# A change to a kernel

A Trainium2 kernel in Tile. Each change is traced through the code before it is run; then its result is given, and at the end why.

## The inputs

From the reference program:

~~~python
D_MODEL = 1024
BATCH = 1
SEQ = 1024
DEPTH = 1
CHUNK = 64
N_META = 16
D_MIX = D_MODEL
D_ATTN = D_MIX // 2
HEAD_DIM = 64
N_HEADS = D_ATTN // HEAD_DIM
D_POOL = D_MIX - D_ATTN
POOL_WINDOWS = (2, 4, 8, 16)
N_POOL_GROUPS = len(POOL_WINDOWS)
POOL_GROUP_DIM = D_POOL // N_POOL_GROUPS
D_IN = 3 * D_ATTN + N_HEADS + D_POOL
D_FF = ((8 * D_MODEL + 3 * 256 - 1) // (3 * 256)) * 256
Q_BLOCK = 128
EPS = 1e-6
kernel_name = "hymba_fox_poolformer_block"
_drawn_inputs = setup_inputs
def setup_inputs(seed: int = 0) -> dict:
    key = jax.random.key(seed)
    ks = jax.random.split(key, 16)
    x = jax.random.normal(ks[0], (BATCH, SEQ, D_MODEL), jnp.float32)
    meta_tokens = jax.random.normal(ks[1], (N_META, D_MODEL), jnp.float32)
    norm1_w = 1.0 + 0.05 * jax.random.normal(ks[2], (DEPTH, D_MODEL), jnp.float32)
    w_in = jax.random.normal(ks[3], (DEPTH, D_MODEL, D_IN), jnp.float32) * D_MODEL ** -0.5
    w_in = w_in.at[:, :, 3 * D_ATTN:3 * D_ATTN + N_HEADS].multiply(0.1)
    b_fgate = 2.0 + 2.0 * jax.random.uniform(ks[4], (DEPTH, N_HEADS), jnp.float32)
    q_norm_w = 1.0 + 0.05 * jax.random.normal(ks[5], (DEPTH, HEAD_DIM), jnp.float32)
    k_norm_w = 1.0 + 0.05 * jax.random.normal(ks[6], (DEPTH, HEAD_DIM), jnp.float32)
    w_pool = jax.random.normal(ks[7], (DEPTH, N_POOL_GROUPS, POOL_GROUP_DIM, POOL_GROUP_DIM),
                               jnp.float32) * POOL_GROUP_DIM ** -0.5
    pool_scale = 1.0 + 0.1 * jax.random.normal(ks[8], (DEPTH, D_POOL), jnp.float32)
    w_out = jax.random.normal(ks[9], (DEPTH, D_MIX, D_MODEL), jnp.float32) * D_MIX ** -0.5
    norm2_w = 1.0 + 0.05 * jax.random.normal(ks[10], (DEPTH, D_MODEL), jnp.float32)
    w_gate = jax.random.normal(ks[11], (DEPTH, D_MODEL, D_FF), jnp.float32) * D_MODEL ** -0.5
    w_up = jax.random.normal(ks[12], (DEPTH, D_MODEL, D_FF), jnp.float32) * D_MODEL ** -0.5
    w_down = jax.random.normal(ks[13], (DEPTH, D_FF, D_MODEL), jnp.float32) * D_FF ** -0.5
    return {"x": x, "meta_tokens": meta_tokens, "norm1_w": norm1_w, "w_in": w_in,
            "b_fgate": b_fgate, "q_norm_w": q_norm_w, "k_norm_w": k_norm_w,
            "w_pool": w_pool, "pool_scale": pool_scale, "w_out": w_out,
            "norm2_w": norm2_w, "w_gate": w_gate, "w_up": w_up, "w_down": w_down}
def setup_inputs(seed=0):
    import zlib
    import numpy as np
    out = dict(_drawn_inputs(seed))
    spreads = {}
    factors = {'q_norm_w': 6.835, 'k_norm_w': 6.639}
    for name, (base, spread) in spreads.items():
        noise = np.random.default_rng([zlib.crc32(name.encode()), seed]).standard_normal(out[name].shape)
        drawn = base * np.exp(spread * noise) if base else spread * noise
        out[name] = __import__('jax').numpy.asarray(drawn.astype(out[name].dtype))
    for name, factor in factors.items():
        out[name] = (out[name] * factor).astype(out[name].dtype)
    return out
~~~

## The kernel

This version passes the check below. Parts that the changes do not touch are left out, as marked.

~~~python
from contextlib import ExitStack
import concourse.bass as bass
import concourse.tile as tile
from concourse import mybir
from concourse._compat import with_exitstack
FT = mybir.dt.float32
FR = mybir.dt.float32r
AF = mybir.ActivationFunctionType
OP = mybir.AluOpType
AX = mybir.AxisListType
D = 1024
KT = D // 128
META = 16
SEQ = 1024
L = META + SEQ
NH = 8
HD = 64
NP = NH // 2
FF = 2816
NF = FF // 128
ST = 9
EPS = 1e-6
BIG = 1e30
CH3 = ((0, 348), (348, 346), (694, 346))
CHQ = ((16, 512), (528, 512))
PRE = 0
VC, VK = 768, 6
RA, LW = 10, 4
NB = (3, 6)
CW, KW, SW, W1 = 2, 2, 3, 3
TL = (2, 3)
NKEEP = 16
LL, LS = 4, 2
LA = 3
MAXN = {0: (2, 0, 0), 1: (0, 2, 2, 2, 2, 2, 2)}
SUBV = 2
MID = 1
AGE = 2
FILL = [0] * 8 + [14 / 40] * 8
@with_exitstack
def block_kernel(ctx, tc, hT, n1w, w_f, w_v, w_u, w_qk, b_f, qnw, knw, w_pool, pscale, w_out, n2w, w_g, w_up, w_d, outT):
    nc = tc.nc
    U = ctx.enter_context(tc.tile_pool(name="U", bufs=1))
    DR = ctx.enter_context(tc.tile_pool(name="DR", bufs=1, space=bass.MemoryType.DRAM))
    PSP = ctx.enter_context(tc.tile_pool(name="PSP", bufs=8, space=bass.MemoryType.PSUM))
    ctx.enter_context(tc.manual_schedule())
    NU, NHS, NAUX = 40, 12, 3
    cnt = [0]
    def nm(s):
        cnt[0] += 1
        return f"{s}_{cnt[0]}"
    def ut(cols, dt=FT, s="u"):
        return U.tile([128, cols], dt, tag="u", bufs=NU, padded_shape=None, name=nm(s))
    def hs(cols, dt=FT, s="h"):
        return U.tile([128, cols], dt, tag="hs", bufs=NHS, name=nm(s))
    def ps(s="ps"):
        return PSP.tile([128, 512], FT, tag="ps", name=nm(s))
    def const(shape, dt, s):
        return U.tile(shape, dt, name=s, bufs=1)
    def f(ap):
        return ap.bitcast(FT)
    mm = nc.tensor.matmul
    V, A, G = nc.vector, nc.scalar, nc.gpsimd
    def table(i):
        A.add_instruction(mybir.InstLoadActFuncSet(name=nc.get_next_instruction_name(), engine=mybir.EngineType.Activation,
                                                   act_func_set_id=i, ins=[], outs=[]))
    onesf = const([128, 128], FT, "onesf")
    G.memset(onesf, 1.0)
    identf = hs(128, FT, "identf")
    G.affine_select(identf, onesf, pattern=[[1, 128]], compare_op=OP.is_equal, fill=0.0, base=0, channel_multiplier=-1)
    ident = const([128, 128], FR, "ident")
    V.tensor_copy(ident, identf)
    ones = const([128, 128], FR, "ones")
    V.tensor_copy(ones, onesf)
    tri = const([128, 128], FT, "tri")
    G.affine_select(tri, onesf, pattern=[[1, 128]], compare_op=OP.is_ge, fill=0.0, base=0, channel_multiplier=-1)
    bones = const([128, 128], FR, "bones")
    G.memset(f(bones), 0.0)
    for i in range(2):
        V.tensor_copy(bones[64 * i:64 * i + 64, 64 * i:64 * i + 64], onesf[64 * i:64 * i + 64, 0:64])
    maskA = const([128, 128], FR, "maskA")
    maskf = hs(128, FT, "maskf")
    G.memset(maskf, 0.0)
    G.affine_select(maskf, maskf, pattern=[[1, 128]], compare_op=OP.is_ge, fill=-BIG, base=0, channel_multiplier=-1)
    V.tensor_copy(maskA, maskf)
    maskB = const([128, 512], FT, "maskB")
    G.memset(maskB, 0.0)
    G.affine_select(maskB[:, 384:], maskB[:, 384:], pattern=[[-1, 128]], compare_op=OP.is_ge, fill=-BIG, base=0, channel_multiplier=1)
    sel = const([16, 8], FT, "sel")
    V.tensor_copy(sel, onesf[:16, :8])
    G.affine_select(sel, sel, pattern=[[1, 8]], compare_op=OP.is_equal, fill=0.0, base=0, channel_multiplier=-1)
    sel2 = hs(8, FT, "sel2")
    G.affine_select(sel2[:16], onesf[:16, :8], pattern=[[1, 8]], compare_op=OP.is_equal, fill=0.0, base=8, channel_multiplier=-1)
    V.tensor_add(sel, sel, sel2[:16])
    n1 = const([128, KT], FT, "n1")
    n2 = const([128, KT], FT, "n2")
    qw = const([128, 1], FT, "qw")
    kw = const([128, 1], FT, "kw")
    psc = const([128, 4], FT, "psc")
    bfg = const([128, NH], FT, "bfg")
    nc.sync.dma_start(n1, n1w)
    def split_w(stage, cols, mk, he, le):
        h, l = mk(cols, FR, "wh"), mk(cols, FR, "wl")
        if he is A:
            A.activation(h, stage, AF.Copy)
        else:
            he.tensor_copy(h, stage)
        le.tensor_tensor(l, stage, f(h), op=OP.subtract)
        return h, l
    def load(src, cols, mk, eng=None):
        t = mk(cols, FT, "wst")
        (eng or nc.sync).dma_start(t, src)
        return t
    def aux(cols, dt=FT, s="ax"):
        return U.tile([128, cols], dt, tag="aux", bufs=NAUX, name=nm(s))
    def rsqrt_newton(g, t, tmp, e1=None):
        (e1 or V).tensor_tensor(tmp, t, g, op=OP.mult)
        V.scalar_tensor_tensor(tmp, tmp, -0.5, g, op0=OP.mult, op1=OP.mult)
        V.scalar_tensor_tensor(g, tmp, 1.5, g, op0=OP.add, op1=OP.mult)
    table(6)
    xh, xl = [], []
    sqacc = None
    wfs = const([128, KT, 16], FR, "wfs")
    fg_ps = [ps("fg") for _ in CH3]
    k0_ps = [ps("k0") for _ in CH3]
    wv = []
    def prep_v(i):
        s = load(w_v[:, 2 * i:2 * i + 2, :].rearrange("p k f -> p (k f)"), 1024, aux)
        h, l = ut(1024, FR, "wh"), ut(1024, FR, "wl")
        A.activation(h[:, :VC], s[:, :VC], AF.Copy)
        if VC < 1024:
            V.tensor_copy(h[:, VC:], s[:, VC:])
        V.tensor_tensor(l, s, f(h), op=OP.subtract)
        wv.append((h, l))
    wk0s = aux(1024, FT, "wk0s")
    wk0 = w_qk[1].rearrange("p k f -> p (k f)")
    wk0h, wk0l = ut(1024, FR, "wh"), ut(1024, FR, "wl")
    def wk0_split(W):
        A.activation(wk0h[:, W], wk0s[:, W], AF.Copy)
        V.tensor_tensor(wk0l[:, W], wk0s[:, W], f(wk0h)[:, W], op=OP.subtract)
    A.dma_start(wk0s[:, :128], wk0[:, :128])
    A.dma_start(wk0s[:, 128:], wk0[:, 128:])
    wf = hs(KT * 8, FT, "wf")
    A.dma_start(wf, w_f.rearrange("p k f -> p (k f)"))
    for k in range(KT):
        xs = ut(L, FT, "xs")
        if k == 0:
            for o, n in CH3:
                nc.sync.dma_start(xs[:, o:o + n], hT[:, 0, o:o + n])
        else:
            nc.sync.dma_start(xs, hT[:, k, :])
        if k == 0:
            wk0_split(slice(0, 128))
            wf3 = wf.rearrange("p (k f) -> p k f", k=KT)
        h, l = ut(L, FR, "xh"), ut(L, FR, "xl")
        for o, n in CH3 if k == 0 else [(0, L)]:
            A.activation(h[:, o:o + n], xs[:, o:o + n], AF.Copy, scale=n1[:, k:k + 1])
            V.scalar_tensor_tensor(l[:, o:o + n], xs[:, o:o + n], n1[:, k:k + 1], f(h)[:, o:o + n], op0=OP.mult, op1=OP.subtract)
            if k == 0 and o == 0:
                V.tensor_copy(wfs[:, :, 0:8], wf3)
                V.tensor_tensor(wfs[:, :, 8:16], wf3, f(wfs)[:, :, 0:8], op=OP.subtract)
        xh.append(h)
        xl.append(l)
        if k == 0:
            wk0_split(slice(128, 1024))
            sqacc = ut(L, FT, "sqacc")
            A.activation(sqacc, xs, AF.Square)
        else:
            sq = ut(L, FT, "sq")
            A.activation(sq, xs, AF.Square)
            G.tensor_tensor(sqacc, sqacc, sq, op=OP.add)
        s0, s1 = k == 0, k == KT - 1
        W = slice(128 * k, 128 * k + 128)
# ... lines 174 to 180 left out
        if k == 3:
            for t, src in ((n2, n2w), (psc, pscale), (bfg, bass.AP(tensor=b_f.tensor, offset=b_f.offset, ap=[[0, 128], [1, NH]]))):
                A.dma_start(t, src)
            for t, src in ((qw, qnw), (kw, knw)):
                for i in range(2):
                    A.dma_start(t[64 * i:64 * i + 64], src)
        if k >= VK:
            prep_v(k - VK)
    V.tensor_scalar(kw, kw, 8.0, None, op0=OP.mult)
# ... lines 190 to 192 left out
    for c, (o, n) in enumerate(CH3):
        A.activation(fgT[:16, o:o + n], fg_ps[c][:16, :n], AF.Copy)
    v32 = [ut(1024, FT, "v32") for _ in range(5)]
    rcol = const([128, ST], FT, "rcol")
    def v_mm(j):
        sz = min(128, L - 128 * j)
        T = slice(128 * j, 128 * j + sz)
        p = ps("v")
        for k in range(KT):
            vh, vl = wv[k // 2]
            W = slice(512 * (k % 2), 512 * (k % 2) + 512)
            mm(p[:sz], xh[k][:, T], vh[:, W], start=k == 0, stop=False)
            mm(p[:sz], xh[k][:, T], vl[:, W], start=False, stop=False)
            mm(p[:sz], xl[k][:, T], vh[:, W], start=False, stop=k == KT - 1)
        return p
    def v_evac(j, p):
        sz = min(128, L - 128 * j)
        A.activation(v32[j // 2][:sz, 512 * (j % 2):512 * (j % 2) + 512], p[:sz], AF.Copy, scale=rcol[:sz, j:j + 1])
    vp = v_mm(0)
    acch, accl = split_w(sqacc, L, ut, A, V)
# ... lines 213 to 216 left out
        sz = min(128, L - 128 * j)
# ... lines 218 to 225 left out
    A.activation(rcol, qcol, AF.Ln)
    A.activation(rcol, rcol, AF.Exp, scale=-0.5)
    rsqrt_newton(rcol, qcol, rtmp)
    for c, (o, n) in enumerate(CH3):
# ... lines 230 to 235 left out
    def qk_evac(p, n, cols, w, out):
        h, l, s = hs(n, FR, "sqh"), hs(n, FR, "sql"), hs(n, FT, "sq")
        A.activation(h, p[:, :n], AF.Square)
        A.activation(s, p[:, :n], AF.Square)
        V.tensor_tensor(l, s, f(h), op=OP.subtract)
        def rest():
# ... lines 242 to 246 left out
            A.activation(g, t, AF.Ln)
            A.activation(g, g, AF.Exp, scale=-0.5)
            G.tensor_tensor(s2, t, g, op=OP.mult)
            def last():
                V.scalar_tensor_tensor(s2, s2, -0.5, g, op0=OP.mult, op1=OP.mult)
                V.scalar_tensor_tensor(g, s2, 1.5, g, op0=OP.add, op1=OP.mult)
                V.scalar_tensor_tensor(out, p[:, :n], w, g, op0=OP.mult, op1=OP.mult)
            later.append(last)
        later.append(rest)
    def run_later(now):
        for g in now:
            g()
# ... lines 259 to 266 left out
    KAT = []
    def gates():
# ... lines 269 to 275 left out
        pz3 = pz[:, :72].rearrange("p (j h) -> p j h", h=8)
        V.tensor_tensor(z3[:, 0:8], pz3[:, 0:8], rcol[:, 0:8, None].to_broadcast([128, 8, 8]), op=OP.mult)
        V.tensor_tensor(z3[:16, 8:9], pz3[:16, 8:9], rcol[:16, 8:9, None].to_broadcast([16, 1, 8]), op=OP.mult)
        V.tensor_tensor(z3, z3, bfg[:, None, :].to_broadcast([128, ST, 8]), op=OP.add)
        mn, d = hs(72, FT, "mn"), hs(72, FT, "d")
        V.tensor_scalar(mn, z, 0.0, None, op0=OP.min)
        V.scalar_tensor_tensor(d, mn, 2.0, z, op0=OP.mult, op1=OP.subtract)
        A.activation(d, d, AF.Exp)
        table(5)
        A.activation(d, d, AF.Ln, bias=1.0)
        table(6)
        lf = hs(72, FT, "lf")
        V.tensor_tensor(lf, mn, d, op=OP.subtract)
        yield
        pl, pt = ps("cl"), ps("ct")
        mm(pl[:, :72], tri, lf, start=True, stop=True)
        mm(pt[:, :72], onesf, lf, start=True, stop=True)
        tot, pre = hs(72, FT, "tot"), hs(72, FT, "pre")
        A.activation(tot, pt[:, :72], AF.Copy)
        V.memset(pre[:, 0:8], 0.0)
        for j in range(1, ST):
# ... lines 297 to 299 left out
        c3 = cum.rearrange("p (j h) -> p j h", h=8)
        KAT.append(ut(L, FR, "kat"))
        kaf = hs(32 * ST, FR, "ka")
        ka4 = kaf.rearrange("p (j h e) -> p j h e", h=8, e=4)
        V.tensor_copy(ka4[:, :, :, 2:4], onesf[:, None, 0:16].to_broadcast([128, ST, 16]).rearrange("p j (h e) -> p j h e", e=2))
        V.tensor_scalar(ka4[:, :, :, 0:1], c3[:, :, :, None], -1.0, None, op0=OP.mult)
        V.scalar_tensor_tensor(ka4[:, :, :, 1:2], c3[:, :, :, None], -1.0, f(ka4)[:, :, :, 0:1], op0=OP.mult, op1=OP.subtract)
        yield
        pk = None
        for j in range(ST):
# ... lines 310 to 312 left out
            o = 128 * (j % 4)
            nc.tensor.transpose(pk.bitcast(FR)[:32, o:o + sz], kaf[:sz, 32 * j:32 * j + 32], ident[:sz, :sz])
            if j % 4 == 3 or j == ST - 1:
                A.activation(KAT[0][:32, 512 * (j // 4):512 * (j // 4) + o + sz], pk[:32, :o + sz], AF.Copy)
        yield
    order = [("q", 0)] + [(c, i) for i in range(1, NP - 1) for c in "kq"]
    order += [("u", g) for g in (3, 2, 1, 0)] + [("k", NP - 1), ("q", NP - 1)]
    staged = []
    def load_w(x):
        c, i = order[x]
        return load((w_u[i] if c == "u" else w_qk[2 * i + (c == "k")]).rearrange("p k f -> p (k f)"), 1024, aux)
    gt = gates()
    for j in range(2, ST):
# ... lines 326 to 330 left out
        if j == 2:
            A.activation(rb, qrow, AF.Ln)
            A.activation(rb, rb, AF.Exp, scale=-0.5)
            rtm = ut(L, FT, "rtm")
            rsqrt_newton(rb, qrow, rtm)
# ... lines 336 to 340 left out
    def proj_mm(w, o, n):
        wh, wl = w
        p = ps("pj")
        for k in range(KT):
            W = slice(128 * k, 128 * k + 128)
            mm(p[:, :n], wh[:, W], xh[k][:, o:o + n], start=k == 0, stop=False)
            mm(p[:, :n], wl[:, W], xh[k][:, o:o + n], start=False, stop=False)
            mm(p[:, :n], wh[:, W], xl[k][:, o:o + n], start=False, stop=k == KT - 1)
        return p
    pooled, late_u, psplit = [None] * 4, [], {}
    def pool(g, u):
        src = u
        for i in range(g + 1):
            w = 1 << i
            lo = 2 * w - 1
            dst = ut(L, FT, "uw")
            G.tensor_tensor(dst[:, lo:], src[:, lo:], src[:, lo - w:L - w], op=OP.add)
            src = dst
        pooled[g] = u[:, META:]
        def last():
            V.scalar_tensor_tensor(pooled[g], src[:, META:], 1.0 / (2 << g), pooled[g], op0=OP.mult, op1=OP.subtract)
        late_u.append(last)
    v_evac(ST - 1, vp)
    for x, (c, i) in enumerate(order):
        if x + 2 < len(order):
            staged.append(load_w(x + 2))
        if c == "u":
            t = ut(L, FT, "u")
        else:
            t = ut(L if c == "k" else SEQ, FT, c + "32")
            (k32 if c == "k" else q32)[i] = t
        if x + 1 == len(order):
            now, later[:] = later[:], []
# ... lines 374 to 377 left out
            for k in range(KT):
                W = slice(128 * k, 128 * k + 128)
# ... lines 380 to 393 left out
            break
        for o, n in CHQ if c == "q" else CH3:
            p = proj_mm(wcur, o, n)
            if o < 512 and n + o < 600 and x + 1 < len(order):
                wnext = split_w(staged.pop(0), 1024, ut, A, V)
            now, later[:] = later[:], []
            if o > 512 and late_u:
                late_u.pop(0)()
            if c == "u":
                V.tensor_tensor(t[:, o:o + n], p[:, :n], rb[:, o:o + n], op=OP.mult)
            else:
                a = o - META if c == "q" else o
                qk_evac(p, n, slice(o, o + n), kw if c == "k" else qw, t[:, a:a + n])
            run_later(now)
        if c == "u":
            pool(i, t)
        wcur = wnext
    mixp = [None] * 4
    def pool_map(g):
        ph, pl = psplit[g]
        h, l = ut(SEQ, FR, "mph"), ut(SEQ, FR, "mpl")
        W = slice(128 * g, 128 * g + 128)
        for b in range(2):
            S = slice(512 * b, 512 * b + 512)
            p = ps("pm")
            mm(p, wph[:, W], ph[:, S], start=True, stop=False)
            mm(p, wpl[:, W], ph[:, S], start=False, stop=False)
            mm(p, wph[:, W], pl[:, S], start=False, stop=True)
            A.activation(h[:, S], p, AF.Copy, scale=psc[:, g:g + 1])
            V.scalar_tensor_tensor(l[:, S], p, psc[:, g:g + 1], f(h)[:, S], op0=OP.mult, op1=OP.subtract)
        mixp[g] = (h, l)
    h2 = [None] * KT
    mixa = []
    def out_mm(mix, w, half):
        p = ps("o")
        S = slice(512 * half, 512 * half + 512)
        n = len(mix)
        for k in reversed(range(n)):
            h, l = mix[k]
            W = slice(128 * k, 128 * k + 128)
            mm(p, w[0][:, W], h[:, S], start=k == n - 1, stop=False)
            mm(p, w[1][:, W], h[:, S], start=False, stop=False)
            mm(p, w[0][:, W], l[:, S], start=False, stop=k == 0)
        return p
    fill_q = []
    split_done = []
    jobs = []
    def out_load(x):
        mix_of, ks, m, first = jobs[x]
        n = 128 * sum(k1 - k0 for k0, k1 in ks)
        s, o = (hs if n <= 512 else aux)(n, FT, "wos"), 0
        for k0, k1 in ks:
            nc.sync.dma_start(s[:, o:o + 128 * (k1 - k0)], w_out[m, :, k0:k1, :].rearrange("p k f -> p (k f)"))
            o += 128 * (k1 - k0)
        return s
    def h_load(x):
        if x < len(jobs) and jobs[x][3] and h2[jobs[x][2]] is None:
            h2[jobs[x][2]] = ut(SEQ, FT, "h2")
            nc.sync.dma_start(h2[jobs[x][2]], hT[:, jobs[x][2], META:])
    def out_split(s):
        n = s.shape[1]
        if n > 512:
            return split_w(s, n, aux, A, G)
        t = aux(2 * n, FR, "wo")
        h, l = t[:, :n], t[:, n:]
        A.activation(h, s, AF.Copy)
        G.tensor_tensor(l, s, f(h), op=OP.subtract)
        return h, l
    wo = {}
    def fill(n):
        while n and fill_q and fill_q[0][0] <= len(split_done):
            fill_q.pop(0)[1]()
            n -= 1
    def out_job(x, b, p=None):
        mix_of, ks, m, first = jobs[x]
        if b == 0:
            if x not in wo:
                wo[x] = out_split(out_load(x))
            for y in (x + 1, x + 2):
                if y < len(jobs) and y not in wo:
                    wo[y] = out_load(y)
            h_load(x)
            h_load(x + 1)
        p = out_mm(mix_of(), wo[x], b) if p is None else p
        S = slice(512 * b, 512 * b + 512)
        V.tensor_tensor(h2[m][:, S], p, h2[m][:, S], op=OP.add)
        if b == 1:
            wo.pop(x)
        elif x + 1 < len(jobs):
            wo[x + 1] = out_split(wo[x + 1])
    def out_fill(need, mix_of, ks, ms, first):
        for m in ms:
            x = len(jobs)
            jobs.append((mix_of, ks, m, first))
            fill_q.extend([(need, lambda x=x: out_job(x, 0)), (need, lambda x=x: out_job(x, 1))])
    vhb = []
    for i in range(2):
        vhb.append([ut(192 * nj, FR, "vh").rearrange("p (j c) -> p j c", c=192) for nj in (5, 4)])
        for t, nj in zip(vhb[i], (5, 4)):
            V.tensor_copy(t[:, :, 64:128], onesf[:, None, 0:64].to_broadcast([128, nj, 64]))
    Mc = [const([128, 4, 68], FR, f"Mc{i}") for i in range(2)]
    for t in Mc:
        G.memset(f(t), 0.0)
        V.tensor_copy(t[:, :, 64:66], onesf[:, 0:8].rearrange("p (a e) -> p a e", e=2))
    heads = {}
    SE = V
    def stack(h):
        q, k = q32[h // 2], k32[h // 2]
        dma = nc.sync.dma_start
        T, B = slice(0, 64), slice(64, 128)
        R, O = (T, B) if h % 2 == 0 else (B, T)
        t = []
        def start():
            t.extend([ut(SEQ, FR, "Q1"), ut(SEQ, FR, "Q2"), ut(L, FR, "K1"), ut(L, FR, "K2")])
            dma(f(t[1])[64:66], f(KAT[0])[4 * h + 2:4 * h + 4, :SEQ])
            dma(f(t[3])[64:68], f(KAT[0])[4 * h:4 * h + 4])
        def kc(o, n):
            C = slice(o, o + n)
            A.activation(t[2][R, C], k[R, C], AF.Copy)
            dma(f(t[3])[T, C], f(t[2])[R, C])
            if h % 2:
                dma(f(t[2])[T, C], f(t[2])[B, C])
        def qc(o, n):
            C = slice(o, o + n)
            A.activation(t[0][R, C], q[R, C], AF.Copy)
            dma(f(t[0])[O, C], f(t[0])[R, C])
        def ql(o, n):
            C = slice(o, o + n)
            SE.tensor_tensor(t[1][T, C], q[R, C], f(t[0])[R, C], op=OP.subtract)
        def kl(o, n):
            C = slice(o, o + n)
            SE.tensor_tensor(t[2][B, C], k[R, C], f(t[2])[R, C], op=OP.subtract)
            if o:
                heads[h] = tuple(t)
        bg.extend([start, lambda: kc(0, 520), lambda: kc(520, 520), lambda: qc(0, 512), lambda: qc(512, 512),
                   lambda: ql(0, 512), lambda: kl(0, 520), lambda: ql(512, 512), lambda: kl(520, 520)])
    def vsplit(h):
        for j, a, e in ((0, 0, 2), (2, 0, 2), (4, 0, 1), (5, 1, 2), (6, 0, 2), (8, 0, 1)):
            def piece(j=j, a=a, e=e):
                sz = min(128, L - 128 * j)
                src = v32[j // 2].rearrange("p (a c) -> p a c", c=512)[:sz, a:e, 64 * h:64 * h + 64]
                t, J = vhb[h % 2][j // 5], slice(j % 5, j % 5 + e - a)
                A.activation(t[:sz, J, 0:64], src, AF.Copy)
                G.tensor_tensor(t[:sz, J, 128:192], src, f(t)[:sz, J, 0:64], op=OP.subtract)
            bg.append(piece)
    bg = []
    def background(n):
        while n and bg:
            bg.pop(0)()
            n -= 1
    mparts = {}
    def mx_steps(h, b):
        Q1, Q2, K1, K2 = heads[h]
        mp = U.tile([128, 4, 3], FT, tag="mp", bufs=3, name=nm("mp"))
        mparts[h, b] = mp
        V.memset(mp, -3e38)
        steps = []
        for a in range(4):
            i = 4 * b + a
            T = slice(128 * i, 128 * i + 128)
            Ls = META + 128 * (i + 1)
            nch = -(-Ls // 512)
            sizes = {1: [Ls], 2: [Ls // 2] * 2, 3: [348, 346, 346]}[nch]
            o = 0
            for c, n in enumerate(sizes):
                def step(T=T, o=o, n=n, a=a, c=c, last=c == nch - 1):
                    p = ps("s")
                    mm(p[:, :n], Q1[:, T], K1[:, o:o + n], start=True, stop=False)
                    mm(p[:, :n], Q2[0:66, T], K2[0:66, o:o + n], start=False, stop=True)
                    if last:
                        V.tensor_tensor_reduce(p[:, :n], p[:, :n], maskB[:, 512 - n:], 1.0, -3e38, OP.add, OP.max,
                                               accum_out=mp[:, a, c:c + 1])
                    else:
                        V.tensor_reduce(mp[:, a, c:c + 1], p[:, :n], op=OP.max, axis=AX.X)
                steps.append(step)
                o += n
        return steps
    mcount = [0]
    def mt(h, b):
        Q2 = heads[h][1]
        mc = Mc[mcount[0] % 2]
        mcount[0] += 1
        mx = U.tile([128, 4], FT, tag="mx", bufs=3, name=nm("mx"))
        V.tensor_reduce(mx, mparts[h, b], op=OP.max, axis=AX.X)
        V.tensor_scalar(mc[:, :, 66:67], mx[:, :, None], -1.0, None, op0=OP.mult)
        V.scalar_tensor_tensor(mc[:, :, 67:68], mx[:, :, None], -1.0, f(mc)[:, :, 66:67], op0=OP.mult, op1=OP.subtract)
        def fin():
            p = ps("mt")
            for a in range(4):
                nc.tensor.transpose(p.bitcast(FR)[:68, 128 * a:128 * a + 128], mc[:, a, :], ident)
            A.activation(Q2[64:68, 512 * b:512 * b + 512], p[64:68], AF.Copy)
        return fin
    a32 = {}
    def sp_steps(h, b):
        Q1, Q2, K1, K2 = heads[h]
        vb = vhb[h % 2]
        last_j = 4 if b == 0 else ST - 1
        state = {}
        def cols_of(j):
            lo = 128 * j - META - 512 * b
            return lo, max(lo, 0)
        def front(js, g):
            p = ps("st")
            p32, ph = ut(512, FT, "p32"), hs(512, FR, "ph")
            g["p32"], g["ph"], g["parts"] = p32, ph, []
            o = 0
            for j in js:
                sz = min(128, L - 128 * j)
                lo, c0 = cols_of(j)
                n = 512 - c0
                T, F = slice(128 * j, 128 * j + sz), slice(512 * b + c0, 512 * b + 512)
                x0 = c0 - lo
                nx = min(n, 128 - x0)
                mm(p[:sz, o:o + n], K1[:, T], Q1[:, F], start=True, stop=False)
                if nx > 0:
                    mm(p[:sz, o:o + nx], ident[:sz, :sz], maskA[:sz, x0:x0 + nx], start=False, stop=False)
                mm(p[:sz, o:o + n], K2[:68, T], Q2[:68, F], start=False, stop=True)
                if g["parts"] and g["parts"][-1][0] == sz:
                    g["parts"][-1][2] = o + n
                else:
                    g["parts"].append([sz, o, o + n])
                o += n
            for sz, o0, o1 in g["parts"]:
                A.activation(ph[:sz, o0:o1], p[:sz, o0:o1], AF.Exp)
                A.activation(p32[:sz, o0:o1], p[:sz, o0:o1], AF.Exp)
        def mid(g, sub):
            ph, pl, p32 = g["ph"], hs(512, FR, "pl"), g["p32"]
            g["P"] = ph, pl
            for sz, o0, o1 in g["parts"]:
                sub.tensor_tensor(pl[:sz, o0:o1], p32[:sz, o0:o1], f(ph)[:sz, o0:o1], op=OP.subtract)
        def back(js, g):
            if js[0] == 0:
                state["pv"] = ps("pv")
            pv = state["pv"]
            ph, pl = g["P"]
            o = 0
            for j in js:
                sz = min(128, L - 128 * j)
                lo, c0 = cols_of(j)
                n = 512 - c0
                v = vb[j // 5][:sz, j % 5]
                mm(pv[:, c0:], v[:, 0:128], ph[:sz, o:o + n], start=j == 0, stop=False)
                mm(pv[:64, c0:], v[:, 128:192], ph[:sz, o:o + n], start=False, stop=False)
                mm(pv[:, c0:], v[:, 0:128], pl[:sz, o:o + n], start=False, stop=j == last_j)
                o += n
        N, Dn = slice(0, 64), slice(64, 128)
        def end_a():
            pv = state["pv"]
            r = state["r"] = ut(512, FT, "r")
            A.activation(r[Dn], pv[Dn], AF.Ln)
            A.activation(r[Dn], r[Dn], AF.Exp, scale=-1.0)
        def end_b():
            pv, r = state["pv"], state["r"]
            if h % 2 == 0 and b == 0:
                a32[h // 2] = ut(SEQ, FT, "a32")
            V.tensor_tensor(pv[Dn], pv[Dn], r[Dn], op=OP.mult)
            V.scalar_tensor_tensor(r[N], pv[Dn], 2.0, r[Dn], op0=OP.subtract, op1=OP.mult)
            E = slice(64 * (h % 2), 64 * (h % 2) + 64)
            V.scalar_tensor_tensor(a32[h // 2][E, 512 * b:512 * b + 512], pv[N], -1.0, r[N], op0=OP.mult, op1=OP.mult)
            if h % 2:
                if b == 0:
                    mixa.append((ut(SEQ, FR, "mh"), ut(SEQ, FR, "ml")))
                mh, ml = mixa[h // 2]
                S = slice(512 * b, 512 * b + 512)
                def piece():
                    A.activation(mh[:, S], a32[h // 2][:, S], AF.Copy)
                    (V if h == NH - 1 else G).tensor_tensor(ml[:, S], a32[h // 2][:, S], f(mh)[:, S], op=OP.subtract)
                bg.extend([piece] + [lambda: None] * 6 + [lambda: split_done.append(h)])
        groups = ((0,), (1,), (2, 3, 4)) if b == 0 else ((0,), (1,), (2,), (3,), (4,), (5,), (6, 7, 8))
        out = []
        for x, js in enumerate(groups):
            g = {}
            out.append((lambda js=js, g=g: front(js, g), lambda sub, g=g: mid(g, sub), lambda js=js, g=g: back(js, g),
                        (end_a, end_b) if x == len(groups) - 1 else None))
        return out
    units = [(h, b) for h in range(NH) for b in range(2)]
    out_fill(0, lambda: mixp, ((4, 8),), range(0, 8), True)
    wo0 = out_load(0)
    out_fill(4, lambda: mixa[0:2], ((0, 2),), range(0, 8), False)
    wo[0] = out_split(wo0)
    h_load(0)
    wo[1] = out_load(1)
    for g in (3, 2, 1, 0):
        pool_map(g)
    stack(0)
    for x in range(2):
        fill(1)
        background(3)
        now, later[:] = later[:], []
        run_later(now)
    background(4)
    vsplit(0)
    for _ in range(7):
        fill(1)
        background(2)
    stack(1)
    for s in mx_steps(*units[0]):
        s()
        background(2)
    fin = mt(*units[0])
    fill(2)
    fin()
    acc = [None, None]
    wc = []
    def wc_prep(i):
        s = hs(512, FT, "wos")
        nc.sync.dma_start(s.rearrange("p (m c) -> p m c", m=2), w_out[2 * i:2 * i + 2, :, 2:4, :].rearrange("m p k f -> p m (k f)"))
        t = ut(1024, FR, "wc")
        A.activation(t[:, :512], s, AF.Copy)
        G.tensor_tensor(t[:, 512:], s, f(t)[:, :512], op=OP.subtract)
        for m in range(2):
            wc.append((t[:, 256 * m:256 * m + 256], t[:, 512 + 256 * m:768 + 256 * m]))
    def c_job(m, b):
        p = out_mm(mixa[2:4], wc[m], b)
        S = slice(512 * b, 512 * b + 512)
        V.tensor_tensor(h2[m][:, S], p, h2[m][:, S], op=OP.add)
        sq = hs(512, FT, "sq2")
        A.activation(sq, h2[m][:, S], AF.Square)
        if m == 0:
            acc[b] = sq
        else:
            G.tensor_tensor(acc[b], acc[b], sq, op=OP.add)
    def spill(ms, b):
        for m in ms:
            nc.sync.dma_start(h2d[m][:, 512 * b:512 * b + 512], h2[m][:, 512 * b:512 * b + 512])
    h2d = [DR.tile([128, SEQ], FT, name=f"h2d{m}") for m in range(KT)]
    r2 = [None, None]
    comb = {}
    def norm2(b):
        st = {}
        def n_a():
            st["a"] = split_w(acc[b], 512, hs, A, V)
        def n_b():
            ah, al = st["a"]
            p, st["t"] = ps("n2"), hs(512, FT, "t2")
            mm(p, ones, ah, start=True, stop=False)
            mm(p, ones, al, start=False, stop=True)
            V.tensor_scalar(st["t"], p, 1.0 / D, EPS, op0=OP.mult, op1=OP.add)
        def n_c():
            r2[b] = hs(512, FT, "r2")
            A.activation(r2[b], st["t"], AF.Ln)
            A.activation(r2[b], r2[b], AF.Exp, scale=-0.5)
        def n_d():
            rsqrt_newton(r2[b], st["t"], hs(512, FT, "tm2"))
        return [n_a, n_b, n_c, n_d]
    def x_half(k, b):
        S = slice(512 * b, 512 * b + 512)
        V.scalar_tensor_tensor(h2[k][:, S], h2[k][:, S], n2[:, k:k + 1], r2[b], op0=OP.mult, op1=OP.mult)
    def x_split(name, k, src, e):
        c = ut(1024, FR, "cb")
        comb.setdefault(name, [None] * 4)[k] = c
        A.activation(c[:, :512], src, AF.Copy)
        dl.append((name, lambda: e.tensor_tensor(c[:, 512:], src, f(c)[:, :512], op=OP.subtract)))
    def x_pieces(b):
        def one(k):
            if k < KT:
                x_half(k, b)
            if k:
                x_split(f"B{k // 5 + 1}{b + 1}", (k - 1) % 4, h2[k - 1][:, 512 * b:512 * b + 512], SE2[k - 1])
        return [(("X", b, k - 1), lambda k=k: one(k)) for k in range(KT + 1)]
    pq, dl = [], []
    def work(n):
        while n and (pq or dl):
            now, dl[:] = dl[:], []
            if pq:
                pq.pop(0)[1]()
            for _, g in now:
                g()
            n -= 1
    def need(tag, name):
        while tag and any(t == tag for t, _ in pq):
            work(1)
        for x in [x for x in dl if x[0] == name]:
            x[1]()
            dl.remove(x)
    def norm_pieces(b, n):
        g = norm2(b)
        pq.append((None, g[0]))
        pq.extend([(None, lambda: None)] * n + [(None, x) for x in g[1:]])
    for m in range(KT):
        fill_q.extend([(7, lambda m=m: c_job(m, 0)), (7, lambda: work(1))])
    def first_half():
        spill(range(KT), 0)
        norm_pieces(0, NB[0])
        pq.extend(x_pieces(0))
# ... lines 779 to 782 left out
    def max_next(k):
        while k:
            if not mq:
                if not ahead or ahead[0][0] not in heads:
                    return
                u = ahead.pop(0)
                mq.extend((u, x) for x in mx_steps(*u))
            u, x = mq.pop(0)
            x()
            if not mq:
                fins.append((u, mt(*u), step))
            k -= 1
# ... lines 795 to 798 left out
    def finish(age):
        while fins and fins[0][2] <= step - age:
            u, g, _ = fins.pop(0)
            g()
            ready.add(u)
    behind, mids, ends = [], [], []
    def drain(to):
        while len(behind) > to:
            g, e = behind.pop(0)
            for m in mids:
                m(V)
            mids.clear()
            g()
            if e:
                e[0]()
                ends.append(e[1])
    hidd = [DR.tile([128, SEQ], FT, name=f"hidd{i}") for i in range(NF)]
    NPR = NF // 2
    SEQ7 = (1, 2, 6, 7, 5, 3, 4)
    BOF = {1: "B11", 2: "B21", 3: "B22", 4: "T4", 5: "T1", 6: "T2", 7: "T3"}
# ... lines 819 to 826 left out
    DROP = range(NKEEP, NF - TL[0])
# ... lines 828 to 830 left out
    def d_ahead(x):
        while dnext[0] < len(dseq) and dnext[0] <= x + LL:
            r, ft = dseq[dnext[0]]
            wraw[r, ft] = load(w_d[ft, :, 512 * r:512 * r + 512], 512, hs)
            if r == 0 or ft in DROP:
                hraw[r, ft] = load(hidd[ft], SEQ, aux)
            dnext[0] += 1
        while dnext[1] < len(dseq) and dnext[1] <= x + LS:
            r, ft = dseq[dnext[1]]
            if (r, ft) in hraw:
                hid[ft] = split_w(hraw.pop((r, ft)), SEQ, ut, A, V)
            s, t = wraw.pop((r, ft)), ut(1024, FR, "wd")
            A.activation(t[:, :512], s, AF.Copy)
            G.tensor_tensor(t[:, 512:], s, f(t)[:, :512], op=OP.subtract)
            wd[r, ft] = t
            dnext[1] += 1
    ws, gate, waiting = {}, {}, []
    WE, UE, XE, SE2 = (V, V, G), G, (V, G, V, G), (V,) * 8
    W0E = {11: V, 12: V, 21: V, 22: G}
    def w_raw(i, u):
        src = (w_up if u else w_g)[i].rearrange("p a k f -> p (a k f)")
        d = ws[i, u] = {"raw": [load(src[:, 1024 * a:1024 * a + 1024], 1024, ut) for a in range(2)], "s": {}}
        r = d["raw"]
        d["A"] = {11: r[0][:, :512], 12: r[0][:, 512:], 21: r[1][:, :512], 22: r[1][:, 512:]}
    w0 = {}
    def w0_load():
        for u in range(2):
            w_raw(0, u)
    def w0_prep(u, n):
        t = w0[u, n] = ut(1024, FR, "w0")
        src = ws[0, u]["A"][n]
        A.activation(t[:, :512], src, AF.Copy)
        dl.append((("w0", n), lambda: W0E[n].tensor_tensor(t[:, 512:], src, f(t)[:, :512], op=OP.subtract)))
    def w_prep(x):
        i, u, j = stream[x]
        d = ws[i, u]
        B = d["A"]
        E = WE[x % len(WE)]
# ... lines 869 to 873 left out
        if j == 3:
            G.tensor_tensor(B[12], B[12], B[11], op=OP.subtract)
        src = B[{1: 11, 2: 12, 6: 11, 7: 21, 5: "s1", 3: 12, 4: 22}[j]]
        t = ut(1024, FR, "ws")
        A.activation(t[:, :512], src, AF.Copy)
        E.tensor_tensor(t[:, 512:], src, f(t)[:, :512], op=OP.subtract)
        d["s"][j] = t
    def product(x):
        i, u, j = stream[x]
        w, p = ws[i, u]["s"].pop(j), ps("gu")
        for k in range(4):
            W, Wl = slice(128 * k, 128 * k + 128), slice(512 + 128 * k, 640 + 128 * k)
            c = comb[BOF[j]][k]
            mm(p, w[:, W], c[:, :512], start=k == 0, stop=False)
            mm(p, w[:, Wl], c[:, :512], start=False, stop=False)
            mm(p, w[:, W], c[:, 512:], start=False, stop=k == 3)
        return p
    def block(i, u, a, b, t, p=None):
        if u == 0:
            t = hs(512, FT, "eg") if t is None else t
            A.activation(t, t if p is None else p, AF.Silu)
            gate[i, a, b] = t
            return
        g = gate.pop((i, a, b))
        t = g if t is None else t
        (UE if p is None else V).tensor_tensor(t, t if p is None else p, g, op=OP.mult)
        waiting.append((2 * i + a, b, t))
    def stores():
        for ft, b, t in waiting:
            A.dma_start(hidd[ft][:, 512 * b:512 * b + 512], t)
        waiting.clear()
    def evac(x, p):
        i, u, j = stream[x]
        d = ws[i, u]
        def tt(out, other):
            V.tensor_tensor(out, p, other, op=OP.add)
        if j == 1:
            d["x"] = hs(512, FT, "ex")
            A.activation(d["x"], p, AF.Copy)
        elif j == 2:
            t = hs(512, FT, "e11")
# ... lines 915 to 926 left out
        elif j == 3:
            tt(d["x"], d["x"])
            block(i, u, 0, 1, d["x"])
        else:
            tt(d["u3"], d["u3"])
            block(i, u, 1, 0, d["u3"])
            ws.pop((i, u))
    raws = []
    for e in stream:
        if e[:2] not in raws:
            raws.append(e[:2])
    first = {e: next(x for x, y in enumerate(stream) if y[:2] == e) for e in raws}
    done_prep = [0]
    def w_ahead(x):
        while raws and first[raws[0]] <= x + RA:
            w_raw(*raws.pop(0))
        while done_prep[0] < len(stream) and done_prep[0] <= x + LW:
            w_prep(done_prep[0])
            done_prep[0] += 1
    T2s = []
    def t_pieces():
        lo, hi = slice(0, 512), slice(512, 1024)
        out = []
        def one(k):
            if k < 4:
                a, c = h2[k], h2[k + 4]
                V.tensor_tensor(a[:, lo], a[:, hi], a[:, lo], op=OP.subtract)
                T2s.append(hs(512, FT, "T2"))
                V.tensor_tensor(T2s[k], c[:, hi], a[:, lo], op=OP.subtract)
            if k:
                a, c = h2[k - 1], h2[k + 3]
                x_split("T2", k - 1, T2s[k - 1], V)
                G.tensor_tensor(a[:, hi], c[:, hi], a[:, hi], op=OP.subtract)
                G.tensor_tensor(c[:, lo], c[:, lo], T2s[k - 1], op=OP.subtract)
        for k in range(5):
            out.append(("T2", lambda k=k: one(k)))
        for name, o, S in (("T3", 0, hi), ("T1", 0, lo), ("T4", 4, lo)):
            for k in range(4):
                out.append((name, lambda k=k, o=o, S=S, name=name: x_split(name, k, h2[k + o][:, S], XE[k])))
        return out
    for n, (h, b) in enumerate(units):
        while (h, b) not in ready:
            if any(u == (h, b) for u, _, _ in fins):
                finish(0)
            else:
                max_next(1)
        if b == 0 and 0 < h < NH - 1:
            stack(h + 1)
        if (h, b) == (NH - 1, 0):
            bg.extend([lambda i=i: wc_prep(i) for i in range(4)])
        if (h, b) == (NH - 1, 1):
            bg.append(w0_load)
            pq.extend((None, lambda u=u, n=n: w0_prep(u, n)) for n in (11, 12, 21, 22) for u in range(2))
        if b == 1 and h + 1 < NH:
            background(99)
            vsplit(h + 1)
        for x, (front, mid, back, end) in enumerate(sp_steps(h, b)):
# ... lines 984 to 988 left out
            if len(mids) > MID:
                mids.pop(0)(V if step % SUBV == 0 else G)
            max_next(MAXN[b][x])
            for e in now:
# ... lines 993 to 1020 left out
    for b in range(2):
        banks = [[ps("gu") for a in range(2)] for u in range(2)]
        for k in range(KT):
# ... lines 1024 to 1033 left out
            work(KW)
            if b and k >= W1:
                w_ahead(k - KT)
        for u in range(2):
# ... lines 1038 to 1056 left out
    for r in range(2):
        order, tl = plan[r]
        pb = {(m, b): ps("d") for m in range(4) for b in range(2)}
        def part(fs, m, b):
            S = slice(512 * b, 512 * b + 512)
            for ft in fs:
                (h, l), w = hid[ft], wd[r, ft]
                W, Wl = slice(128 * m, 128 * m + 128), slice(512 + 128 * m, 640 + 128 * m)
                s0, s1 = ft == order[0], ft == order[-1]
                mm(pb[m, b], w[:, W], h[:, S], start=s0, stop=False)
                mm(pb[m, b], w[:, Wl], h[:, S], start=False, stop=False)
                mm(pb[m, b], w[:, W], l[:, S], start=False, stop=s1)
        def leave(ft):
            wd.pop((r, ft))
            if r or ft in DROP:
                hid.pop(ft)
# ... lines 1073 to 1093 left out
def kernel(**inputs):
# ... lines 1095 to 1098 left out
    def cols(w, n):
        return w.reshape(-1, 128, n, 128).transpose(2, 1, 0, 3)
    def pairs(w):
        return w.reshape(2, 4, 128, NF // 2, 2, 128).transpose(3, 2, 4, 0, 1, 5).reshape(NF // 2, 128, 4, 4, 128)
    hT = np.concatenate([a["meta_tokens"], a["x"][0]], axis=0).T.reshape(KT, 128, L).transpose(1, 0, 2)
    w_in = a["w_in"][0]
# ... lines 1105 to 1126 left out
    for name, x in arrays.items():
        x = np.ascontiguousarray(x)
        feed[f"in_{name}"] = x
        args.append(nc.dram_tensor(f"in_{name}", x.shape, mybir.dt.from_np(x.dtype), kind="ExternalInput").ap())
    args.append(nc.dram_tensor("outT", (KT, 128, SEQ), FT, kind="ExternalOutput").ap())
# ... lines 1132 to 1134 left out
    out = r.results[0]["outT"].reshape(D, SEQ)
    return np.ascontiguousarray(out.T)[None]
~~~

## The check

Each version is built for the chip and then run in the instruction-level simulator with its race detector on. The run must end, and the outputs must be finite and agree with the reference within bounds. A version can fail by a data race, a semaphore race, a deadlock, NaN or inf, wrong values, a read of memory that it has not written, or a refusal by the build. The simulator fills memory that was never written with NaN and refuses most reads of bytes that still belong to an earlier tile. Tile gives a tile its slot at its first write; tiles of one tag take their slots in the order in which the code first writes them, while other ready work may be reordered; a deadlock over slots is found when the kernel is built.

## Change 1, to the kernel above

~~~diff
--- before.py
+++ after.py
@@ -25,7 +25,7 @@
 CHQ = ((16, 512), (528, 512))
 PRE = 0
 VC, VK = 768, 6
-RA, LW = 10, 4
+RA, LW = 12, 5
 NB = (3, 6)
 CW, KW, SW, W1 = 2, 2, 3, 3
 TL = (2, 3)
@@ -33,8 +33,9 @@
 LL, LS = 4, 2
 LA = 3
 MAXN = {0: (2, 0, 0), 1: (0, 2, 2, 2, 2, 2, 2)}
-SUBV = 2
+SUBV = 4
 MID = 1
+ND, DIRECT = 2, (0, 1, 2, 3)
 AGE = 2
 FILL = [0] * 8 + [14 / 40] * 8
 @with_exitstack
@@ -44,7 +45,7 @@
     DR = ctx.enter_context(tc.tile_pool(name="DR", bufs=1, space=bass.MemoryType.DRAM))
     PSP = ctx.enter_context(tc.tile_pool(name="PSP", bufs=8, space=bass.MemoryType.PSUM))
     ctx.enter_context(tc.manual_schedule())
-    NU, NHS, NAUX = 40, 12, 3
+    NU, NHS, NAUX = 41, 10, 3
     cnt = [0]
     def nm(s):
         cnt[0] += 1
@@ -491,6 +492,8 @@
         vhb.append([ut(192 * nj, FR, "vh").rearrange("p (j c) -> p j c", c=192) for nj in (5, 4)])
         for t, nj in zip(vhb[i], (5, 4)):
             V.tensor_copy(t[:, :, 64:128], onesf[:, None, 0:64].to_broadcast([128, nj, 64]))
+    vd = ut(1024, FT, "vd").rearrange("p (i j c) -> p i j c", i=2, j=4)
+    V.tensor_copy(vd[:, :, :, 64:128], onesf[:, None, 0:64].to_broadcast([128, 8, 64]).rearrange("p (i j) c -> p i j c", i=2))
     Mc = [const([128, 4, 68], FR, f"Mc{i}") for i in range(2)]
     for t in Mc:
         G.memset(f(t), 0.0)
@@ -533,6 +536,10 @@
                 sz = min(128, L - 128 * j)
                 src = v32[j // 2].rearrange("p (a c) -> p a c", c=512)[:sz, a:e, 64 * h:64 * h + 64]
                 t, J = vhb[h % 2][j // 5], slice(j % 5, j % 5 + e - a)
+                if h in DIRECT and j < ND:
+                    A.activation(vd[:, h % 2, j:j + 2, 0:64], src, AF.Copy)
+                    if j < 2:
+                        return
                 A.activation(t[:sz, J, 0:64], src, AF.Copy)
                 G.tensor_tensor(t[:sz, J, 128:192], src, f(t)[:sz, J, 0:64], op=OP.subtract)
             bg.append(piece)
@@ -592,9 +599,11 @@
         def cols_of(j):
             lo = 128 * j - META - 512 * b
             return lo, max(lo, 0)
+        def direct(js):
+            return h in DIRECT and js[-1] < ND
         def front(js, g):
             p = ps("st")
-            p32, ph = ut(512, FT, "p32"), hs(512, FR, "ph")
+            p32, ph = ut(512, FT, "p32"), None if direct(js) else hs(512, FR, "ph")
             g["p32"], g["ph"], g["parts"] = p32, ph, []
             o = 0
             for j in js:
@@ -614,9 +623,12 @@
                     g["parts"].append([sz, o, o + n])
                 o += n
             for sz, o0, o1 in g["parts"]:
-                A.activation(ph[:sz, o0:o1], p[:sz, o0:o1], AF.Exp)
+                if ph is not None:
+                    A.activation(ph[:sz, o0:o1], p[:sz, o0:o1], AF.Exp)
                 A.activation(p32[:sz, o0:o1], p[:sz, o0:o1], AF.Exp)
         def mid(g, sub):
+            if g["ph"] is None:
+                return
             ph, pl, p32 = g["ph"], hs(512, FR, "pl"), g["p32"]
             g["P"] = ph, pl
             for sz, o0, o1 in g["parts"]:
@@ -625,6 +637,11 @@
             if js[0] == 0:
                 state["pv"] = ps("pv")
             pv = state["pv"]
+            if g["ph"] is None:
+                j, = js
+                lo, c0 = cols_of(j)
+                mm(pv[:, c0:], vd[:, h % 2, j], g["p32"][:, :512 - c0], start=j == 0, stop=False)
+                return
             ph, pl = g["P"]
             o = 0
             for j in js:
~~~

### Trace

1. The diff in order.
 - `RA, LW = 12, 5`: reach of `w_ahead` (tag "u": raw pairs and "ws" tiles).
 - `SUBV = 4`: which of V or G runs `mid`.
 - `ND, DIRECT = 2, (0, 1, 2, 3)`: new names.
 - `NU, NHS = 41, 10`: slots of tags "u" and "hs".
 - `vd`: a new "u" tile viewed [128, 2, 4, 128], ones in columns 64:128.
 - `vsplit`: copies V of tiles 0 and 1 into `vd` for heads 0 to 3 and returns.
 - `front`: no `ph` for a direct group. `mid`: returns at once. `back`: one fp32 matmul from `vd` and `p32` into `pv`.

2. Space in bytes per partition. A "u" slot is 1040*4 = 4160, an "hs" slot 512*4 = 2048, an "aux" slot 4096. Before: 40*4160 = 166400, 12*2048 = 24576, 3*4096 = 12288, together 203264. Constants: six of 512 (onesf, ident, ones, tri, bones, maskA) = 3072, maskB 2048, wfs 512, the two Mc 2176, small ones about 260, mp and mx 192, about 8260 in all. The old total is about 211524 and the new one 64 more, about 211588, below about 208 KiB. The remaining bytes, about 1,200, cover the padding of the small tiles.

3. Does `vd` have the right shape and contents? 2*4*128 = 1024 columns match `ut(1024)`. The ones source is `onesf[:, None, 0:64]` broadcast to [128, 8, 64] and split into i=2, j=4, matching `vd[:, :, :, 64:128]`. V writes SBUF from SBUF, which is legal.

4. `vsplit` at h=0, first piece (0, 0, 2): sz = 128, src is `v32[0]` viewed [128, 2, 64], and the destination `vd[:, 0, 0:2, 0:64]` is [128, 2, 64]. The next piece has j = 2, so `j < ND` is false and the old path runs. At h=3 the slot index is 1. At h=4 the condition is false and all pieces write `vhb`.

5. The early return leaves tiles 0 and 1 of `vhb` without V for heads 0 to 3. Does anything read them? `groups` starts with (0,), (1,) for both b, and `direct(js)` has `js[-1] < 2`, so exactly those two groups go direct. Group (2, 3, 4) has js[-1] = 4 and group (2,) has 2; both use `vb` tiles written by the later pieces. Head 4 writes tiles 0 and 1 before its own reads. No read of unwritten bytes here.

6. Is `p32` filled where `back` reads it? For j=0, b=0: lo = -16, c0 = 0, n = 512, columns 0:512 written. For j=1, b=0: lo = 112, c0 = 112, n = 400; `front` writes p32[:128, 0:400] and `back` reads `[:, :512 - c0]` = 400. For b=1, j=1: lo = -400, c0 = 0, 512 columns. sz is 128 in all of them, so reading all partitions is covered. The masked part gets exp(-1e30) = 0 as before.

7. The matmul itself: stationary [128, 128] fp32, moving [128, n] fp32, n at most 512, output one bank. Both operands are FT, as in `mm(pl[:, :72], tri, lf, ...)`. Rows 0:64 get V^T P, rows 64:128 the row sums. The split form gave vh*ph + vl*ph + vh*pl, so the direct form computes the same product without dropping vl*pl. The values agree.

8. Accumulation bits in `pv`. The first matmul of the bank is j=0 with start over c0 = 0, all 128 rows, so all four quadrants are cleared and set. j=1 adds, and the final group holds `last_j` (4 or 8), never direct, so `stop` is given. The denominators in `end_a` and `end_b` keep their meaning.

9. `mid` on a direct group: `g["P"]` is never set, and `back` returns before `ph, pl = g["P"]`. The unpacking `j, = js` has one element. `SUBV = 4` moves subtractions to G; operands pl, p32, ph are in SBUF, and GpSimd may read those.

10. Reuse of `vd[:, h % 2]` by head h+2. `vsplit(h + 1)` is called at the start of unit (h, 1), after the three groups of (h, 0). If `behind` holds at most LA = 3, only groups of head h remain, which read the other half. The use of `drain` lies in left-out lines, but tile 0 of `vhb` carried the same hazard under the same calls, and Tile tracks the WAR on `vd` between PE and A by access, so no race arises.

11. Slots of "u" in attention. `p32` of a direct group now lives until `back` rather than `mid`: with three groups behind, about two extra slots, plus `vd`, against one added slot. At head 1: v32 5, q32/k32 6, heads 8 (head 0's Q and K are released after its fronts), vhb 4, KAT 1, h2 8, a32 1, mixa 2, r 1, p32 4, vd 1, in total 41. That just fits if `mixp` is released by then. The printed lines before the loop over units leave five pool items unfinished, which keep `mixp` live, and how soon they run depends on left-out lines. This cannot be closed from the print.

12. Slots of "hs" with 10. For heads 4 to 7: three groups behind hold 5 or 6 tiles, a new ph and pl bring 7, and two raw "wos" tiles or acc, ah, al bring 9 or 10. Tight, no excess visible. Direct groups take none.

13. FF stream. comb holds 7*4 = 28 tiles. With RA = 12 the third raw pair loads at x = 2 (first = 14), while pair 0 had its last prep at x = 1 (1+5 = 6), so 4 raw slots. Preps x..x+5 are 6. The sum is 38, below 41. At k = 3 of the second half, x = -5 now loads the pair with first = 7 two steps earlier and preps one tile: w0 8, B tiles up to 16, h2 8, raws 4, prep 1 give 37, within 41 even with the raws of i = 0 alive. Parts of `w_prep` and `evac` are left out; they may add a sum tile or two.

14. Weighing. Values, shapes, bits and written bytes are all closed. The only candidate fault is a slot deadlock at build, in attention over "u" or at the tail over "hs", and the printed lines do not show one. The riskiest new access is the read of `vd` and `p32` in `back`; it is closed by the copy into `vd[:, h % 2, j:j + 2, 0:64]` and by the Exp into `p32`. The forecast is a pass, with deadlock as the main alternative.

Verdict before the run: it passes the check (chance of passing: 69 in 100).

### Result

The version passed the check.

## Why change 1 passed

A near version deadlocked:

~~~text
DeadlockException: Deadlock detected!
Tile K1_388_2237 (needed by I-2241, InstActivation from kernel.py::512) is waiting for a slot of tag 'u' of pool 'U' (bufs=38); all of that tag's slots are held by K1_354_2035, K2_355_2036, K2_389_2238, Q1_352_2033, Q2_353_2034, Q2_387_2236, h2_330_1952, h2_349_2014, h2_366_2093, h2_371_2136, h2_376_2175, h2_381_2210, k32_140_865, k32_188_1099, k32_277_1710, k32_73_440, kat_110_642, mph_332_1956, mph_336_1970, mph_340_1984, mph_344_1998, mpl_333_1957, mpl_337_1971, mpl_341_1985, mpl_345_1999, q32_124_777, q32_168_1004, q32_216_1238, q32_300_1832, v32_59_362, v32_60_363, v32_61_364, v32_62_365, [cut]
[cut]
~~~

From that version to this one (the hunks that bear on the fault; 6 others are left out):

~~~diff
--- before.py
+++ after.py
@@ -45,5 +46,5 @@
     PSP = ctx.enter_context(tc.tile_pool(name="PSP", bufs=8, space=bass.MemoryType.PSUM))
     ctx.enter_context(tc.manual_schedule())
-    NU, NHS, NAUX = 38, 16, 3
+    NU, NHS, NAUX = 41, 10, 3
     cnt = [0]
     def nm(s):
@@ -492,4 +493,6 @@
         for t, nj in zip(vhb[i], (5, 4)):
             V.tensor_copy(t[:, :, 64:128], onesf[:, None, 0:64].to_broadcast([128, nj, 64]))
+    vd = ut(1024, FT, "vd").rearrange("p (i j c) -> p i j c", i=2, j=4)
+    V.tensor_copy(vd[:, :, :, 64:128], onesf[:, None, 0:64].to_broadcast([128, 8, 64]).rearrange("p (i j) c -> p i j c", i=2))
     Mc = [const([128, 4, 68], FR, f"Mc{i}") for i in range(2)]
     for t in Mc:
~~~

The weakest place is the supply of "u" slots at `stack(1)`, kept right by `NU, NHS, NAUX = 41, 10, 3`. The near version had 38 and stopped at K1_388, first written by an InstActivation, likely `A.activation(t[2][R, C], k[R, C], AF.Copy)`.

The printed part of the message names 33 holders: six Q/K tiles, six h2, four k32, kat, eight mph/mpl, four q32 and four v32. The cut five are likely the last v32 and the four vh tiles. K2_389 and Q2_387 are already held through the DMAs in `start`; K1 and Q1 are still to come. So that moment needs 38 + 2 = 40. This matches the 40 of the passing kernel before the change. The pair 0 q32 and k32 are read by the same stack's later pieces, and mixp by the pool jobs still queued; under `tc.manual_schedule()` each engine keeps the written order, so the wait could not end.

`vd` adds one long-lived slot: 41 of 41. The rule, that a tile needs a free slot of its tag at first write, comes from the check's text and the message. With `NU` left at 40 this count is one short (not run). Later states in attention depend on left-out lines; only the pass closes them. The new reads hold by `vd[:, h % 2, j:j + 2, 0:64]` and the Exp into `p32`.

On a chip. No chip run of this version is shown, and a pass in the simulator leaves that open.

The trace in hindsight. The forecast was right. Step 11 decided it: it named "u" slots as the risk and set `vd` against the one added slot. Its sum of 41 at head 1 adds up, but it leaves out the eight mixp tiles, as it says, and no step counts the prologue at `stack(1)`, where the near version stopped and where the need is also 41. Step 2 recounts to about 211588 bytes, and the build's acceptance settles its padding doubt. Steps 10 and 11 rested partly on left-out lines. Step 12 was an estimate, and step 13 took the order of `stream` from left-out lines. The pass settles these slot doubts for the build; it does not show their exact peaks.

To carry over. When a change adds a long-lived tile to a shared tag with a nearly full pool, list the tag's live tiles at each prologue burst of first writes, here `stack(1)`, as well as in the main loop. Count tiles still owed to queued jobs as held.
